# A change to a kernel

A Trainium2 kernel in raw Bass. Each change is traced through the code before it is run; then its result is given, and at the end why.

## The inputs

From the reference program:

~~~python
D_MODEL = 1024
BATCH = 1
SEQ = 512
DEPTH = 1
DEC_BATCH = 8
DEC_SEQ = 1
PAST_LEN = 512
PAGE_SIZE = 128
D_MIX = D_MODEL
H_A = 6
DK_A = 64
DV_A = 64
CHUNK_A = 64
H_B = 6
DK_B = 32
DV_B = 64
H_C = 4
DH_C = 64
DILATED_PAIRS = ((128, 1), (512, 4), (2048, 16))
QB_C = 128
QB_B = 128
N_GROUPS = 4
EXPERTS_PER_GROUP = 4
N_EXPERTS = N_GROUPS * EXPERTS_PER_GROUP
TOP_K_IN_GROUP = 2
D_FF_E = 512
PLE_DIM = 256
RMS_EPS = 1e-6
MASK_VALUE = -1e30
COL_SIZES = (H_A * DK_A, H_A * DK_A, H_A * DV_A, H_A * DV_A,
             H_B * 2 * DK_B, H_B * 2 * DK_B, H_B * DV_B,
             H_C * DH_C, H_C * DH_C, H_C * DH_C,
             H_C * DH_C, H_C * DH_C, H_C * DH_C,
             H_C * DH_C, H_C * DH_C, H_C * DH_C)
N_IN = 2 * H_A * DK_A + 2 * H_A * DV_A + 2 * H_B * 2 * DK_B + H_B * DV_B + 3 * len(DILATED_PAIRS) * H_C * DH_C
kernel_name = 'hybrid_hgrn2_diffattn_dilated_hmoe_step'
~~~

The reference program's inputs, by name, type and shape:

~~~text
x_prompt: float32 [1, 512, 1024]
x_sample: float32 [8, 1, 1024]
state_hgrn: float32 [1, 8, 6, 64, 64]
cache_k_diff: float32 [1, 40, 128, 6, 2, 32]
cache_v_diff: float32 [1, 40, 128, 6, 64]
cache_win128: float32 [1, 8, 128, 2, 4, 64]
cache_win512: float32 [1, 8, 512, 2, 4, 64]
cache_win2048: float32 [1, 8, 512, 2, 4, 64]
page_table: int32 [8, 4]
p_prompt: float32 [1, 1, 512, 256]
p_sample: float32 [1, 8, 1, 256]
norm_mix: float32 [1, 1024]
w_in: float32 [1, 1024, 4992]
hgrn_lb_logits: float32 [1, 384]
hgrn_norm: float32 [1, 64]
diff_lambda: float32 [1, 4, 32]
diff_norm: float32 [1, 64]
w_out: float32 [1, 1024, 1024]
norm_ffn: float32 [1, 1024]
router_group_w: float32 [1, 1024, 4]
router_group_b: float32 [1, 4]
router_expert_w: float32 [1, 1024, 16]
router_expert_b: float32 [1, 16]
moe_w_gate: float32 [1, 16, 1024, 512]
moe_w_up: float32 [1, 16, 1024, 512]
moe_w_down: float32 [1, 16, 512, 1024]
norm_ple: float32 [1, 1024]
ple_w_gate: float32 [1, 1024, 1024]
ple_w_proj: float32 [1, 256, 1024]
norm_final: float32 [1024]
~~~

## The kernel

This version passes the check below. Parts that the changes do not touch are left out, as marked.

~~~python
import numpy as np
import concourse.bass as bass
from concourse import mybir
from contextlib import ExitStack
F32 = mybir.dt.float32
BF16 = mybir.dt.bfloat16
I32 = mybir.dt.int32
U8 = mybir.dt.uint8
ALU = mybir.AluOpType
ACT = mybir.ActivationFunctionType
AX = mybir.AxisListType
P = 128
D = 1024
DC = D // P
SEQ = 512
NT = SEQ // P
NS = 8
NTOK = SEQ + NS
# ... lines 19 to 26 left out
NG = 3
WIN = (128, 512, 512)
DIL = (1, 4, 16)
NEG = -1e30
EPS = 1e-6
NGRP = 4
EPG = 4
NE = 16
FF = 512
FC = FF // P
PLE = 256
PC = PLE // P
MAXT = NE + (2 * NTOK - NE) // P
CAPW = FF * DC * 2 + D * FC
BIG = 1e30
SCALE_A = 64 ** -0.5
SCALE_B = 32 ** -0.5
SCALE_C = 64 ** -0.5
LAM_INIT = 0.8 - 0.6
LEVELS = 7
BIGT = 1e9
LN_SPLIT = 2.0 ** -63
C_COL = 7 * SLAB
def tile_rows(i):
    return P if i < NT else NS
PART = 2
PE_STEPS = ("lev_mm", "kt", "h_out", "h_state", "dst_v", "dst_o")
H_SHARE = 1.6
D_SHARE = 1.7
NEW_FILL = 4
ORDER = (0, 1, 2, 4, 5, 6, 7, 9, 11, 8, 10, 12, 3)
Q_LAG, Q_EVERY = 11, 5
C_PACE = dict(dec_wt=3, dec_v=2)
KR_EARLY = 4
RO_EVERY = 10
def projection_units():
    units = []
    for s in ORDER:
        col = s * SLAB
        if s < 7:
            kinds = ("FM", "FM", "TM", "TM", "FM", "FM", "TM")[s]
            if kinds == "FM":
                units += [("FM", s, c * P, P, (s, c)) for c in range(3)]
            else:
                units += [("TM", s, 0, SLAB, (s, i)) for i in range(NT)]
        else:
            g, half = divmod(col - C_COL, 768)
            if half == 0:
                units += [("FM", s, c * P, P, (7 + g, c)) for c in range(3)]
            else:
                units += [("FM", s, 0, P, (7 + g, 3))]
                units += [("TM", s, P, 2 * P, (7 + g, i)) for i in range(NT)]
        units.append(("SM", s, 0, SLAB, None))
        units[-1], units[-2] = units[-2], units[-1]
    out = []
    for n, un in enumerate(units):
        out.append(un)
        if n and units[n - 1][0] == "SM":
            out.append(("SS", units[n - 1][1], 0, SLAB, None))
    if out[-1][0] == "SM":
        out.append(("SS", out[-1][1], 0, SLAB, None))
    return out
def unit_marks(units):
    last = {sl: max(u for u in range(len(units)) if units[u][1] == sl and units[u][0] != "SS") for sl in range(NSLAB)}
    summed = {units[u][1]: u for u in range(len(units)) if units[u][0] == "SS"}
    return last, summed
def dilated_units():
    out = [("res", x, c) for x in range(NT) for c in range(2)]
    return out + [("band", x, c) for x in range(NT) for c in range(2)]
def unit_keys(n):
    kind, x, _ = dilated_units()[n]
    return 2 if kind == "res" or x else 1
def schedule(units):
    last, summed = unit_marks(units)
    steps, todo = [], [(u, c, c + PART) for u, un in enumerate(units) for c in ((0,) if un[0] == "SS" else range(0, DC, PART))]
    def project_one():
        u, c0, c1 = todo.pop(0)
        steps.append(("proj", u, c0, c1))
        at = ORDER.index(units[u][1])
        if u == last[units[u][1]] and c1 == DC and at + 2 < NSLAB:
            steps.append(("slab", at + 2))
            if at < 8:
                steps.extend([("copy", 1 + x, at) for x in range(2)])
            elif at < 10:
# ... lines 111 to 114 left out
    def weave(seq, share):
        owed = 0
        for st in seq:
            steps.append(st)
# ... lines 119 to 125 left out
    steps.append(("samp_t",))
    project(last[1] + 2)
    steps.append(("act_fn",))
    project(last[1] + 4)
    steps.append(("log_f",))
    project(max(last[2], summed[2]))
    steps.append(("state_in",))
    h = []
    nlev = NT * LEVELS
    j = 0
    h += [("lev_d", 0), ("lev_e", 0)]
    for i in range(NT):
        h += [("io_a", i), ("lev_mm", i, 0), ("io_b", i)]
        for l in range(1, LEVELS + 1):
            j = i * LEVELS + l - 1
            if j + 1 < nlev:
                h += [("lev_d", j + 1), ("lev_e", j + 1)]
            h += [("lev_q", j), ("lev_cp", i, l - 1), ("lev_mm", i, l)]
            if l == 3:
                h.append(("kt", i))
        h += [("lev_cp", i, LEVELS), ("h_out", i), ("h_state", i)]
    weave(h, H_SHARE)
    weave([("dst_v", b) for b in range(NS)] + [("dst_new",)], 0.3)
    for _ in range(NEW_FILL):
        project_one()
    steps.append(("dst_o",))
    steps.append(("state_out",))
    project(last[6])
    nd = NT * HB
    d = []
    for n in range(nd + 2):
        if n < nd:
            d.append(("d_s", n))
        if 1 <= n <= nd:
            d.append(("d_t", n - 1))
        if n >= 2:
# ... lines 162 to 174 stand in the diff
    keys, at_q = [("dec_q", b) for b in range(NS)], None
    fresh = True
    stop = len(units)
    owed = 0
    for k, st in enumerate(d):
        steps.append(st)
        owed += D_SHARE
        while todo and todo[0][0] < stop and owed >= 1:
            project_one()
            owed -= 1
        if at_q is None and todo[0][0] > summed[11]:
            at_q = k + Q_LAG
            steps += [("q_out",), ("cached", 0, 0), ("cached", 1, 0)]
        if at_q is not None and keys and k >= at_q:
            b = keys[0][1]
            steps.append(keys.pop(0))
            steps.append(("cached", b + 2, 0) if b + 2 < NS else ("cached", b + 2 - NS, 1))
            at_q = k + Q_EVERY
        if fresh and (not todo or todo[0][0] > summed[12]):
            fresh = False
            steps.append(("dec_new",))
    project(stop - 1)
    for _, b in keys:
        steps += [("dec_q", b), ("cached", b + 2, 0) if b + 2 < NS else ("cached", b + 2 - NS, 1)]
    if fresh:
        steps.append(("dec_new",))
    free, ro, n_ro, owed, open_ = 0, 0, 0, 0, True
    for k, st in enumerate(c):
        steps.append(st)
        if todo:
            project_one()
# ... lines 206 to 210 left out
        if not todo and k == ro:
            steps.append(("gate_mul",))
        if not todo and k > ro and (k - ro) % RO_EVERY == 2 and (k - ro) // RO_EVERY < NT:
            steps.append(("ro", (k - ro) // RO_EVERY))
            n_ro += 1
        if side and not todo and k >= free:
            steps.append(side.pop(0))
            kind = steps[-1]
            if kind[0] == "dec_v" and kind[1] % 2 and kind[1] // 2 + 2 < NS:
                steps.append(("cached", kind[1] // 2 + 2, 1))
            free = k + C_PACE.get(kind[0], 1)
    for kind in side:
        steps.append(kind)
        if kind[0] == "dec_v" and kind[1] % 2 and kind[1] // 2 + 2 < NS:
            steps.append(("cached", kind[1] // 2 + 2, 1))
    steps.append(("dec_out",))
    steps += [("ro", i) for i in range(n_ro, NT)]
    late = [("krows", u) for u in range(KR_EARLY, n_kr)]
    for i in range(NT):
        steps += [("mt", i)] + late[:1]
        late = late[1:]
        if i == 0:
            steps.append(("dec_join",))
    return steps + late + [("dec_sum",), ("ro", NT)]
def key_row_units():
    out = []
    for i in range(NT):
        out.append((i, (1, 2)))
    return out + [(i, None) for i in range(NT)] + [(NT - 1, (0,))]
def hybrid_kernel(nc, a, o):
    ctx = ExitStack()
    with ctx:
# ... lines 243 to 252 left out
        cF = EXPERT[:, at0:at0 + 12 * SEQ].rearrange("p (g q t) -> p g q t", g=NG, q=4)
        at0 += 12 * SEQ
# ... lines 255 to 267 left out
        S = EXPERT[:, at0:at0 + SLAB].rearrange("p (c n) -> p c n", c=3)
# ... lines 269 to 277 left out
        XM = sb("XM", [P, NT + 1, D])
# ... lines 279 to 283 left out
        dF_ = sb("dF", [P, 6 * SEQ])
# ... lines 285 to 287 left out
        wk = sb("wk", [P, 2, 3 * SEQ])
        work, work2 = wk[:, 0], wk[:, 1]
        PT = sb("PT", [P, 2, SEQ])
        ident = sb("ident", [P, P])
        ones = sb("ones", [P, P])
        identb = sb("identb", [P, P], BF16)
        mband = sb("mband", [P, 2 * P], BF16)
# ... lines 295 to 303 left out
        ps = ctx.enter_context(nc.psum_tensor("ps", [P, 8, 512], F32))
# ... lines 305 to 321 left out
        part = [kdil[0].rearrange("p g n -> p (g n)")[:, 0:SLAB], work[:, 2 * SEQ:2 * SEQ + SLAB]]
# ... lines 323 to 326 left out
        st0 = 2 * DC * SLAB + 12 * SEQ + 2 * NT * SLAB + (NT + 1) * SLAB + NT * NG * 256
        qrep = [aF_[:, k0:k0 + NQ], EXPERT[:, st0:st0 + NQ]]
        SC = aF_[:, k0 + NQ:k0 + NQ + 96].rearrange("p (g r) -> p g r", g=NG)
        SD = EXPERT[:, 2 * DC * SLAB + 12 * SEQ + 1152:2 * DC * SLAB + 12 * SEQ + 1536].rearrange("p (j r) -> p j r", j=PAGES)
# ... lines 331 to 337 left out
        kst = [[wk[:, k, 2 * SEQ:3 * SEQ] for k in range(2)], [EXPERT[:, z1 + k * SLAB:z1 + (k + 1) * SLAB] for k in range(2)]]
# ... lines 339 to 343 left out
        ds = EXPERT[:, 2 * DC * SLAB + 12 * SEQ:2 * DC * SLAB + 12 * SEQ + NT * SLAB]
# ... lines 345 to 362 left out
        names = """act_seq dve_seq pool_seq cload nload consts rstd_ok xn_ok xt_pe xt_ok gain_pe gain_ok unit_pe unit_ok outs
            tab_ok row_in row_exp samp_t_pe samp_t_ok prep_e prep_f prep_ln prep_ok
            lev_d lev_e lev_q lev_pe lev_cp io_d io_e io_ok kt_pe kt_ok h_out_pe h_out_ok h_st_pe h_st_ok
            d_s_pe d_max d_exp d_a d_t_pe d_t_ok d_o_pe d_o_ok c_s_pe c_max c_exp c_t_pe c_t_ok c_o_pe c_o_ok res_ok res_st res_ld mg_d mg_e
# ... lines 367 to 372 left out
        S_ = {n: sem(n) for n in names}
# ... lines 374 to 389 left out
        wflat = wk[:].rearrange("p a n -> p (a n)")
# ... lines 391 to 420 left out
        before = take(4, 4)
        place = [take(4) for _ in range(2)]
# ... lines 423 to 425 left out
        eq = [take(T5 * 5, 4) for _ in range(2)]
# ... lines 427 to 429 left out
        gm, gs, gw, e2, w1, w2 = (take(T5) for _ in range(6))
        t4 = take(T5, 4)
        m12, ek, rk, xk, qk, tk, mk = (take(2 * T5) for _ in range(7))
        q4 = take(2 * T5, 4)
        n4 = take(NE, 4)
        nx, incl, exc = (take(NE) for _ in range(3))
# ... lines 436 to 443 left out
        idxc = [take(1, dt=I32) for _ in range(2)]
# ... lines 445 to 454 left out
        plp_, prow, pTt = [], [], []
        for base, n_rows in ((z0, PP_EARLY), (CAPW + DC * FF, T5 - PP_EARLY)):
            plp_.append(EXPERT[:, base:base + PC * D].rearrange("p (c n) -> p c n", c=PC))
            base += PC * D
            prow += [EXPERT[:, base + k * PLE:base + (k + 1) * PLE] for k in range(n_rows)]
            base += n_rows * PLE
            pTt.append([EXPERT[:, base + k * PLE:base + (k + 1) * PLE].rearrange("p (c t) -> p c t", c=PC) for k in range(2)])
        assert base + 2 * PLE <= CAPW + 2 * DC * FF
        SEQ_P = (0, NT, 1, 2, 3)
        PG_AT = {(0, 0): 1, (0, 1): 2, (2, 0): 3, (1, 1): 4, (2, 1): 5, (3, 0): 6, (3, 1): 7, (4, 0): 8, (4, 1): 9}
        junk = wflat[:, 2 * D:3 * D]
        xflat = xT[:].rearrange("p c t -> p (c t)")
        pproj = [xflat[:, k * D:(k + 1) * D] for k in range(NT)] + [samp_[:, N_IN - D:N_IN]]
        assert off[0] <= N_IN - D
        ybuf = [[aflat[:, k * D:(k + 1) * D] for k in range(2)], [aflat[:, (2 + k) * D:(3 + k) * D] for k in range(2)]]
        UNITS = projection_units()
        NU = len(UNITS)
        LASTU, SUMU = unit_marks(UNITS)
        STEPS = schedule(UNITS)
        H_END = STEPS.index(("state_out",))
        LATER = {UNITS[st[1]][1] for st in STEPS[H_END:] if st[0] == "proj" and UNITS[st[1]][0] == "SM" and st[2] == 0}
        PART0_LAST = max(SUMU[sl] for sl in range(NSLAB) if sl not in LATER)
        CU = dilated_units()
        NCU = len(CU)
        xflat0 = xT[:].rearrange("p c t -> p (c t)")
        CW = 256 + 2 * HC
        assert NT * CW <= DC * NTOK - NS * SLAB
        resid = xflat0[:, 0:NT * CW].rearrange("p (r n) -> p r n", r=NT)
        res_d = dram("res_d", [SEQ, CW])
        resn = fst[:, 0:32].rearrange("p (i n) -> p i n", i=NT)
        bst = fst[:, 32:64].rearrange("p (i n) -> p i n", i=NT)
# ... lines 486 to 491 stand in the diff
        KR_ALL = [16 * sum(KR_DMAS[k::2]) for k in range(2)]
        KR_FIRST = [16 * sum(KR_DMAS[k:KR_EARLY:2]) for k in range(2)]
        WO_AT = {(0, 0): 1, (0, 1): 2, (1, 0): 3, (1, 1): 4, (2, 0): 5, (NT, 0): 6, (2, 1): 7, (3, 0): 8, (3, 1): 9}
        WO_ALL = 9
        KPER = 2 * PAGES // 2 + NG
        Q_STORES = 16 * 10
        block = ctx.enter_context(nc.Block())
        def f2(ap, n):
            return ap.unsqueeze(2).to_broadcast([ap.shape[0], ap.shape[1], n])
        def rows_of(buf, i):
            return buf[:, :, i * P:(i + 1) * P]
        @block.sync
        def _(sp):
            for i in range(NT + 1):
                src = a["x_prompt"][0, i * P:(i + 1) * P, :] if i < NT else a["x_sample"].rearrange("b t d -> (b t) d")
                sp.dma_start(XM[0:tile_rows(i), i, :], src).then_inc(xload[i], 16)
            w = a["w_in"][0].rearrange("(c p) n -> p c n", p=P)
            wins = [a["cache_win128"], a["cache_win512"], a["cache_win2048"]]
            outs = [0]
            def out(dst, src):
                outs[0] += 1
                sp.dma_start(dst, src).then_inc(S_["outs"], 16)
            def load_slab(at):
                if at >= 2:
                    sp.wait_ge(S_["unit_pe"], 1 + LASTU[ORDER[at - 2]])
                sl = ORDER[at]
                sp.dma_start(slab[at % 2], w[:, :, sl * SLAB:(sl + 1) * SLAB]).then_inc(slabload[at % 2], 16)
            def copy(g, b):
                n = WIN[g] - 1
                out(o["win_sample"][g][0, b, 0:n].rearrange("r k h d -> (r k h d)").rearrange("(a n) -> a n", a=16),
                    wins[g][0, b, 1:n + 1].rearrange("r k h d -> (r k h d)").rearrange("(a n) -> a n", a=16))
# ... lines 523 to 546 left out
            def cached(b, kv):
# ... lines 548 to 550 left out
                elif kv == 1 and b < 2:
                    sp.wait_ge(S_["kused"], NS - 1 + b)
                elif kv == 1:
# ... lines 554 to 567 left out
            def outputs():
# ... lines 569 to 576 left out
                for i in range(NT):
                    out(o["v_diff_prompt"][0, 0, i * P:(i + 1) * P].rearrange("t h d -> t (h d)"), bvT[:, i])
                    for g in range(NG):
                        lo = i * P - (SEQ - WIN[g])
# ... lines 581 to 652 left out
        def _(pool):
# ... lines 654 to 661 left out
            seq(g.memset(identb[:], 0.0))
            seq(g.memset(ident[:], 0.0))
            g.affine_select(out=identb[:], in_=identb[:], compare_op=ALU.not_equal, fill=1.0, base=0,
                            pattern=[[-1, P]], channel_multiplier=1).then_inc(S_["consts"], 1)
            g.affine_select(out=ident[:], in_=ident[:], compare_op=ALU.not_equal, fill=1.0, base=0,
# ... lines 667 to 673 left out
            seq(g.memset(mband[:], 0.0))
            seq(g.affine_select(out=mband[:, 0:P], in_=mband[:, 0:P], compare_op=ALU.is_ge, fill=NEG, base=0,
                                pattern=[[1, P]], channel_multiplier=-1))
            g.affine_select(out=mband[:, P:2 * P], in_=mband[:, P:2 * P], compare_op=ALU.is_ge, fill=NEG, base=0,
# ... lines 678 to 698 left out
            def krows(u):
# ... lines 700 to 706 left out
                for k, g in enumerate(groups):
                    lo = i * P - (SEQ - WIN[g])
# ... lines 709 to 711 left out
            def c_pv(n):
# ... lines 713 to 721 left out
            does = dict(krows=krows, c_pv=c_pv)
# ... lines 723 to 762 left out
        def _(act):
# ... lines 764 to 774 left out
            for i in range(NT + 1):
# ... lines 776 to 779 left out
                s.activation(rstd[0:r, i:i + 1], ssq[0:r, i:i + 1], ACT.Exp, scale=-0.5).then_inc(S_["rstd_ok"], 1)
# ... lines 781 to 789 left out
            s.activation(lb, lb, ACT.Exp).then_inc(S_["row_exp"], 1)
            act.wait_ge(S_["row_in"], 3)
            s.activation(tmp[:, 0:2], tmp[:, 0:2], ACT.Exp).then_inc(S_["row_exp"], 1)
            def proj(u, k0, k1):
# ... lines 794 to 805 left out
                elif kind == "SS":
                    src, dst = src[0:NS, 0:SLAB], samp[:, sl * SLAB:(sl + 1) * SLAB]
                elif kind == "TM":
# ... lines 809 to 811 left out
                else:
                    g, c = at
                    if g < 2:
                        dst = aF[:, g, c, 0:SEQ]
                    elif g < 7:
# ... lines 817 to 822 left out
            def samp_t():
                act.wait_ge(S_["samp_t_pe"], 1)
                s.activation(aF[:, 0:2, :, SEQ:NTOK].rearrange("p a c t -> p (a c) t"),
# ... lines 826 to 833 left out
            def log_f():
                s.preload_act_table_set("natural_log")
                for c in range(3):
                    act.wait_ge(S_["prep_f"], c + 1)
                    fb = wk[:].rearrange("p a n -> p (a n)")[:, c * NTOK:(c + 1) * NTOK]
# ... lines 839 to 845 left out
            def lev_e(j):
# ... lines 847 to 849 left out
                s.activation(Dv[:, :, 1], Dv[:, :, 1], ACT.Exp)
                s.activation(Dv[:, :, 0], Dv[:, :, 0], ACT.Exp, scale=-1.0).then_inc(S_["lev_e"], 1)
            def io_a(i):
# ... lines 853 to 855 left out
                s.activation(work2[:, 768:1152].rearrange("p (c t) -> p c t", c=3), rows_of(bF, i), ACT.Exp)
                s.activation(work2[:, 1152:1536], work2[:, 1152:1536], ACT.Exp, scale=-1.0).then_inc(S_["io_e"], 1)
# ... lines 858 to 865 left out
                s.activation(XM[:, i, 0:SLAB].rearrange("p (c e v) -> p c e v", c=3, e=2),
                             ps[:, 6, 0:SLAB].rearrange("p (c e v) -> p c e v", c=3, e=2),
                             ACT.Copy).then_inc(S_["h_out_ok"], 1)
            def d_s(n):
                act.wait_ge(S_["d_max"], n + 1)
                if n == 0:
                    act.wait_ge(S_["s_new"], 1)
                K = (n // HB + 1) * P
                if n >= 2:
                    act.wait_ge(S_["d_t_pe"], n - 1)
                for m in range(2):
                    last = s.activation(wk[:, n % 2, m * SEQ:m * SEQ + K], ps[:, 2 + 2 * (n % 2) + m, 0:K], ACT.Exp,
                                        bias=negm[:, 2 * (n % 2) + m:2 * (n % 2) + m + 1],
                                        accum_out=den[:, 2 * (n % 2) + m:2 * (n % 2) + m + 1])
                last.then_inc(S_["d_exp"], 1)
            def d_t(n):
                K = (n // HB + 1) * P
                act.wait_ge(S_["d_t_pe"], n + 1)
                if n >= 2:
                    act.wait_ge(S_["d_o_pe"], n - 1)
                s.activation(PT[:, n % 2, 0:K], ps[:, 6, 0:K], ACT.Copy).then_inc(S_["d_t_ok"], 1)
            def d_pv(n):
                i, h = divmod(n, HB)
                if h == HB - 1:
                    act.wait_ge(S_["d_o_pe"], n + 1)
                    s.activation(XM[:, i, SLAB:2 * SLAB], ps[:, 7, 0:SLAB], ACT.Copy).then_inc(S_["d_o_ok"], 1)
            def stats(n):
                kind, x, c = CU[n]
                if kind == "res":
                    return resid[:, x, 256 + 2 * c:258 + 2 * c], resid[:, x, 260 + 2 * c:262 + 2 * c]
                return bst[:, x, 2 * c:2 * c + 2], bst[:, x, HC + 2 * c:HC + 2 * c + 2]
# ... lines 897 to 909 stand in the diff
                N = 2 * unit_keys(n) * P
                act.wait_ge(S_["c_t_pe"], n + 1)
                if n >= 2:
                    act.wait_ge(S_["c_o_pe"], n - 1)
                else:
                    act.wait_ge(S_["d_o_pe"], NT * HB)
                s.activation(PT[:, n % 2, 0:N], ps[:, 6, 0:N], ACT.Copy).then_inc(S_["c_t_ok"], 1)
            def c_pv(n):
                kind, x, c = CU[n]
                if kind == "res" and c == 1:
                    act.wait_ge(S_["c_o_pe"], n + 1)
                    s.activation(resid[:, x, 0:256], ps[:, 7, 0:256],
                                 ACT.Copy).then_inc(S_["res_ok"], 1)
                if kind == "band" and c == 1:
                    act.wait_ge(S_["mg_d"], x + 1)
                    g_ = mgw[x % 2]
                    s.activation(g_[:, 0:2 * HC], g_[:, 0:2 * HC], ACT.Exp).then_inc(S_["mg_e"], 1)
            def krows(u):
                i, groups = KU[u]
                act.wait_ge(S_["kr_pe"], u + 1)
                if u >= 2:
                    act.wait_ge(kr_out[u % 2], 16 * sum(KR_DMAS[u % 2:u:2]))
                if u == KR_EARLY:
                    act.wait_ge(S_["ot_pe"], 2)
                stage = kst[u >= KR_EARLY][u % 2]
                w = SLAB if groups is None else 256 * len(groups)
                s.activation(stage[:, 0:w], ps[:, u % 2, 0:w], ACT.Copy).then_inc(S_["kr_ok"], 1)
            def dec_soft():
                act.wait_ge(S_["row_ok"], 1)
                s.activation(RD, RD, ACT.Exp, bias=st96[:, 0:1], accum_out=st96[:, 1:2])
                s.activation(RC, RC, ACT.Exp, bias=st32[:, 0:1], accum_out=st32[:, 1:2]).then_inc(S_["row_exp"], 1)
# ... lines 941 to 944 left out
            def dst_v(b):
                if b == 0:
                    act.wait_ge(S_["h_st_ok"], NT)
                    act.wait_ge(S_["h_out_pe"], NT)
                    s.activation(fex, bF[:, :, SEQ:NTOK], ACT.Exp).then_inc(S_["row_exp"], 1)
            def ro(i):
# ... lines 951 to 953 left out
                s.activation(q, q, ACT.Exp, scale=-0.5).then_inc(S_["ro_e"], 1)
# ... lines 955 to 960 left out
            does = dict(proj=proj, samp_t=samp_t, act_fn=act_fn, log_f=log_f, gate_fn=gate_fn, lev_e=lev_e, io_a=io_a, kt=kt, h_out=h_out, d_s=d_s,
                        d_t=d_t, d_pv=d_pv, c_s=c_s, c_t=c_t, c_pv=c_pv, krows=krows, dec_soft=dec_soft, dst_v=dst_v,
# ... lines 963 to 967 left out
            def inv_rms(i, sem_name):
# ... lines 969 to 972 left out
                s.activation(rstd[0:r, i:i + 1], ssq[0:r, i:i + 1], ACT.Exp, scale=-0.5).then_inc(S_[sem_name], 1)
# ... lines 974 to 1008 left out
            s.activation(t4, t4, ACT.Exp).then_inc(S_["gexp"], 1)
            act.wait_ge(S_["rt_e"], 2)
            s.activation(e2, e2, ACT.Exp).then_inc(S_["gexp"], 1)
# ... lines 1012 to 1051 left out
            def rms(p, ready, sem_name):
# ... lines 1053 to 1057 left out
                s.activation(rstd[0:r, i:i + 1], ssq[0:r, i:i + 1], ACT.Exp, scale=-0.5).then_inc(S_[sem_name], 1)
# ... lines 1059 to 1099 left out
        def _(dve):
# ... lines 1101 to 1130 left out
            seq(v.tensor_reduce(sel4, ident[:].rearrange("p (a n) -> p n a", a=4)[:, 0:NS, :], AX.X, ALU.add))
            v.tensor_copy(xS[:, :, 0:NS], xT[:, :, SEQ:NTOK]).then_inc(S_["xt_ok"], 1)
# ... lines 1133 to 1146 left out
            v.tensor_reduce(tmp[:, 0:2], small[:, 320:384].rearrange("p (a d) -> p a d", a=2), AX.X,
# ... lines 1148 to 1173 left out
            def act_fn():
# ... lines 1175 to 1178 left out
                for c in range(3):
                    fb = wk[:].rearrange("p a n -> p (a n)")[:, c * NTOK:(c + 1) * NTOK]
# ... lines 1181 to 1184 left out
            def log_f():
                for c in range(3):
                    fb = wk[:].rearrange("p a n -> p (a n)")[:, c * NTOK:(c + 1) * NTOK]
# ... lines 1188 to 1230 left out
            def lev_cp(i, l):
# ... lines 1232 to 1235 left out
                for e in range(2):
                    att = work2[:, e * SLAB:(e + 1) * SLAB].rearrange("p (c t) -> p c t", c=3)
                    src = ps[:, 2 + 2 * (k % 2) + e, 0:SLAB].rearrange("p (c t) -> p c t", c=3)
                    if l == 0:
                        last = v.tensor_tensor(att, src, ident[:].unsqueeze(1).to_broadcast([P, 3, P]), ALU.mult)
# ... lines 1241 to 1262 left out
                    dve.wait_ge(S_["h_out_pe"], i + 1)
                    seq(v.tensor_tensor(Sadd, src, bm, ALU.mult))
                    seq(v.tensor_tensor(S, S, f2(ebl, P), ALU.mult))
                    v.tensor_tensor(S, S, Sadd, ALU.add).then_inc(S_["h_st_ok"], 1)
                else:
                    dve.wait_ge(S_["consts"], 5)
                    v.tensor_tensor(S, src, bm, ALU.mult).then_inc(S_["h_st_ok"], 1)
                dve.wait_ge(S_["h_st_ok"], i + 1)
            def d_s(n):
                if n:
                    weigh(n - 1)
                K = (n // HB + 1) * P
                dve.wait_ge(S_["d_s_pe"], n + 1)
                if n >= 2:
                    dve.wait_ge(S_["d_exp"], n - 1)
                v.tensor_reduce(negm[:, 2 * (n % 2):2 * (n % 2) + 2], ps[:, 2 + 2 * (n % 2):4 + 2 * (n % 2), 0:K],
                                AX.X, ALU.max, negate=True).then_inc(S_["d_max"], 1)
            def d_t(n):
                if n == NT * HB - 1:
                    weigh(n)
            def weigh(n):
                K = (n // HB + 1) * P
                dve.wait_ge(S_["d_exp"], n + 1)
                r = rec[:, 2 * (n % 2):2 * (n % 2) + 2]
                W = wk[:, n % 2, :]
                seq(v.reciprocal(r, den[:, 2 * (n % 2):2 * (n % 2) + 2]))
                seq(v.tensor_scalar(r[:, 1:2], r[:, 1:2], nlam, None, ALU.mult))
                seq(v.tensor_scalar(W[:, 0:K], W[:, 0:K], r[:, 0:1], None, ALU.mult))
                v.scalar_tensor_tensor(out=W[:, 0:K], in0=W[:, SEQ:SEQ + K], scalar=r[:, 1:2], in1=W[:, 0:K],
                                       op0=ALU.mult, op1=ALU.add).then_inc(S_["d_a"], 1)
            def c_s(n):
                kind, x, c = CU[n]
# ... lines 1295 to 1301 stand in the diff
                if kind == "res" or c == 0:
                    return
                g_ = mgw[x % 2]
                if x == 0:
                    dve.wait_ge(S_["res_ld"], 32)
                dve.wait_ge(S_["c_exp"], n + 1)
                dve.wait_ge(S_["c_max"], n + 1)
                both = g_[:, 0:2 * HC].rearrange("p (a h) -> p a h", a=2)
                top, tot = g_[:, 8:12], g_[:, 12:16]
                seq(v.tensor_tensor(top, resn[:, x, 0:HC], bst[:, x, 0:HC], ALU.min))
                v.tensor_tensor(g_[:, 0:HC], top, bst[:, x, 0:HC], ALU.subtract)
                v.tensor_tensor(g_[:, HC:2 * HC], top, resn[:, x, 0:HC], ALU.subtract).then_inc(S_["mg_d"], 1)
                dve.wait_ge(S_["mg_e"], x + 1)
                v.tensor_tensor(g_[:, 16:20], g_[:, 0:HC], bst[:, x, HC:2 * HC], ALU.mult)
                seq(v.tensor_tensor(tot, g_[:, HC:2 * HC], resn[:, x, HC:2 * HC], ALU.mult))
                seq(v.tensor_tensor(tot, tot, g_[:, 16:20], ALU.add))
                seq(v.reciprocal(tot, tot))
                seq(v.tensor_tensor(both, both, tot.unsqueeze(1).to_broadcast([P, 2, HC]), ALU.mult))
                out = XM[:, x, 2 * SLAB:D]
                seq(v.tensor_tensor(out.rearrange("p (h d) -> p h d", h=HC), out.rearrange("p (h d) -> p h d", h=HC),
                                    f2(g_[:, HC:2 * HC], 64), ALU.mult))
                dve.wait_ge(S_["c_o_pe"], n + 1)
                for h in range(HC):
                    last = v.scalar_tensor_tensor(out=out[:, 64 * h:64 * h + 64],
                                                  in0=ps[:, 7, 64 * h:64 * h + 64],
                                                  scalar=g_[:, h:h + 1], in1=out[:, 64 * h:64 * h + 64],
                                                  op0=ALU.mult, op1=ALU.add)
                last.then_inc(S_["c_o_ok"], 1)
            samp3 = samp[:, C_COL:].rearrange("b (g s n) -> b g s n", g=NG, s=3)
            def dec_new():
                dve.wait_ge(S_["unit_ok"], SUMU[12] + 1)
                seq(v.tensor_reduce(hms, ident[0:96, 0:96].rearrange("p (b r) -> p r b", b=NS), AX.X, ALU.add))
                seq(v.tensor_reduce(mB, ident[0:96, 0:96].rearrange("p (b r) -> p b r", b=NS), AX.X, ALU.add))
                seq(v.tensor_reduce(hsel, ident[0:32, 0:32].rearrange("p (b r) -> p r b", b=NS), AX.X, ALU.add))
                seq(v.tensor_reduce(mC, ident[0:32, 0:32].rearrange("p (b r) -> p b r", b=NS), AX.X, ALU.add))
                seq(v.tensor_reduce(st96[:, 3:4], hms.rearrange("p (h m) -> p m h", m=2)[:, 1:2, :], AX.X, ALU.add))
# ... lines 1338 to 1341 left out
                seq(v.tensor_reduce(snd, dcst[:, 0:SLAB].rearrange("p (r d) -> p r d", d=32), AX.X, ALU.add))
                for g in range(NG):
                    seq(v.tensor_tensor(dcst[:, 0:256], samp3[:, g, 0], samp3[:, g, 1], ALU.mult))
                    seq(v.tensor_reduce(snc[:, g], dcst[:, 0:256].rearrange("p (r d) -> p r d", d=64), AX.X, ALU.add))
                seq(v.tensor_tensor(MD.rearrange("p (b r) -> p b r", b=NS), snd.unsqueeze(1).to_broadcast([NS, NS, 12]),
                                    f2(ident[0:NS, 0:NS], 12), ALU.mult))
                for g in range(NG):
                    last = v.tensor_tensor(MC[:, g], snc[:, g].unsqueeze(1).to_broadcast([NS, NS, HC]),
                                           f2(ident[0:NS, 0:NS], HC), ALU.mult)
                last.then_inc(S_["dec_row"], 1)
            def dec_q(b):
                kp, kd = kpage[b % 2], kdil[b % 2]
                dve.wait_ge(S_["bq_ok"], b + 1)
                v.tensor_reduce(SD[:, :, 12 * b:12 * b + 12], kp.rearrange("p j (r d) -> p j r d", d=32), AX.X, ALU.add)
                v.tensor_reduce(SC[:, 0:2, 4 * b:4 * b + 4], kd[:, 0:2].rearrange("p g (r d) -> p g r d", d=64),
                                AX.X, ALU.add)
                v.tensor_reduce(SC[0:32, 2, 4 * b:4 * b + 4], kd[0:32, 2].rearrange("p (r d) -> p r d", d=64), AX.X,
                                ALU.add).then_inc(S_["kused"], 1)
            def dec_soft():
# ... lines 1361 to 1365 left out
                v.tensor_reduce(st96[:, 0:1], RD, AX.X, ALU.max, negate=True)
                v.tensor_reduce(st32[:, 0:1], RC, AX.X, ALU.max, negate=True).then_inc(S_["row_ok"], 1)
# ... lines 1368 to 1378 left out
            def dec_wt():
                dve.wait_ge(S_["bq_ok"], NS + 1)
                dve.wait_ge(S_["dec_pe"], 2)
                for j in range(PAGES):
                    v.tensor_reduce(ADz[:, j, :, 0:HB],
                                    ps[:, 0, j * 96:(j + 1) * 96].rearrange("p (b h m) -> p b h m", b=NS, m=2), AX.X, ALU.add)
# ... lines 1385 to 1387 left out
                v.tensor_reduce(anew[:, 0:6], ps[0:NS, 1, 128:140].rearrange("p (h m) -> p h m", m=2), AX.X, ALU.add)
# ... lines 1389 to 1400 left out
            def dst_v(b):
# ... lines 1402 to 1406 left out
                for e in range(2):
                    h = slice(64 * e, 64 * e + 64)
                    last = v.tensor_tensor(stK[h, b], vb[h, :, e],
                                           f2(kF[h, :, SEQ + b], 64), ALU.mult)
                last.then_inc(S_["kv_ok"], 1)
            def dst_new():
# ... lines 1413 to 1418 left out
                seq(v.tensor_tensor(Qz, id8.rearrange("p (b e) -> p b e", b=NS).unsqueeze(1).to_broadcast([P, 3, NS, NS]),
                                    qF[:, :, SEQ:NTOK].unsqueeze(3).to_broadcast([P, 3, NS, NS]), ALU.mult))
# ... lines 1421 to 1443 left out
            def ro(i):
# ... lines 1445 to 1451 left out
                X = XM[:, i, 0:2 * SLAB]
                sq = rosq
                X3 = X.rearrange("p (h v) -> p h v", h=12)
                seq(v.tensor_tensor(sq, X, X, ALU.mult))
                v.tensor_reduce(q, sq.rearrange("p (h v) -> p h v", h=12), AX.X, ALU.add).then_inc(S_["ro_sq"], 1)
                dve.wait_ge(S_["ro_e"], i + 1)
                seq(v.tensor_tensor(X3, X3, f2(q, 64), ALU.mult))
                v.tensor_tensor(X[:, 0:SLAB], X[:, 0:SLAB], gT[:, i], ALU.mult)
# ... lines 1460 to 1480 left out
            does = dict(act_fn=act_fn, log_f=log_f, gate_fn=gate_fn, lev_d=lev_d, lev_q=lev_q, lev_cp=lev_cp, io_a=io_a, io_b=io_b, h_state=h_state,
                        d_s=d_s, d_t=d_t, c_s=c_s, c_pv=c_pv, dec_new=dec_new, dec_q=dec_q, dec_soft=dec_soft, dec_norm=dec_norm, gate_mul=gate_mul,
# ... lines 1483 to 1561 left out
            v.tensor_reduce(rs, G, AX.X, ALU.add)
            seq(v.tensor_reduce(cs, G.rearrange("p s e f -> p s f e"), AX.X, ALU.add))
# ... lines 1564 to 1578 left out
            def pick(out, values):
                seq(v.tensor_tensor(twice, O4, values, ALU.mult))
                seq(v.tensor_reduce(out, t12, AX.X, ALU.add))
            seq(v.tensor_reduce(gm, gl, AX.X, ALU.max))
# ... lines 1583 to 1589 left out
            seq(v.tensor_reduce(nx, n4, AX.X, ALU.add))
# ... lines 1591 to 1595 left out
            seq(v.tensor_reduce(qk, q4, AX.X, ALU.add))
# ... lines 1597 to 1607 left out
            seq(v.tensor_reduce(tabf[:, NE:MAXT], xcmp, AX.X, ALU.add))
# ... lines 1609 to 1622 left out
            seq(v.tensor_reduce(gs, t4, AX.X, ALU.add))
# ... lines 1624 to 1672 left out
            def gate_columns(p):
# ... lines 1674 to 1680 left out
                elif p >= 2:
# ... lines 1682 to 1706 left out
        def _(pe):
# ... lines 1708 to 1710 left out
            t.transpose(ps[:, 7, 0:27], work2[0:27, 0:P], ident[0:27, 0:27]).then_inc(S_["gain_pe"], 1)
            for i in range(NT + 1):
# ... lines 1713 to 1716 left out
                for c in range(DC):
                    last = t.transpose(ps[:, 2 * (i % 2) + c // 4, (c % 4) * P:(c % 4) * P + r],
                                       XM[0:r, i, c * P:(c + 1) * P], ident[0:r, 0:r])
                last.then_inc(S_["xt_pe"], 1)
            pe.wait_ge(S_["xt_ok"], 2 * (NT + 1) + 1)
            def proj(u, k0, k1):
# ... lines 1723 to 1729 left out
                for c in range(k0, k1):
                    if kind == "FM":
                        last = t.matmul(ps[:, u % 2, :], W_[:, c, c0:c0 + w], xT[:, c, 0:SEQ],
                                        start=(c == 0), stop=(c == DC - 1))
                    elif kind == "TM":
                        i = at[1]
                        rows_ = cols(xT[:, c, 0:SEQ])[:, i] if at[0] > 7 else xT[:, c, i * P:(i + 1) * P]
                        last = t.matmul(ps[:, u % 2, 0:w], rows_,
                                        W_[:, c, c0:c0 + w], start=(c == 0), stop=(c == DC - 1))
                    elif kind == "SM":
# ... lines 1740 to 1745 left out
            def samp_t():
                pe.wait_ge(S_["unit_ok"], SUMU[1] + 1)
                for c in range(6):
                    last = t.transpose(ps[:, 2, 8 * c:8 * c + 8], samp[:, c * P:(c + 1) * P], ident[0:NS, 0:NS])
# ... lines 1750 to 1768 left out
            def kt(i):
# ... lines 1770 to 1772 left out
                for c in range(3):
                    last = t.transpose(ps[:, 7, c * P:(c + 1) * P], work2[:, 1152 + c * P:1152 + (c + 1) * P], ident[:])
# ... lines 1775 to 1795 left out
            def d_s(n):
                i, h = divmod(n, HB)
                K = (i + 1) * P
# ... lines 1799 to 1805 left out
                for m in range(2):
                    r = slice(64 * e + 32 * m, 64 * e + 32 * m + 32)
                    t.matmul(ps[:, 2 + 2 * (n % 2) + m, 0:K], dF[r, 0, c, i * P:(i + 1) * P], dF[r, 1, c, 0:K],
                             start=True, stop=False)
                for m in range(2):
                    last = t.matmul(ps[:, 2 + 2 * (n % 2) + m, i * P:K], identb[:], mband[:, P:2 * P],
                                    start=False, stop=True)
                last.then_inc(S_["d_s_pe"], 1)
            def d_t(n):
                i = n // HB
                pe.wait_ge(S_["d_a"], n + 1)
                if n >= 1:
                    pe.wait_ge(S_["d_t_ok"], n)
                else:
                    pe.wait_ge(S_["s_o_ok"], 1)
                for k in range(i + 1):
                    last = t.transpose(ps[:, 6, k * P:(k + 1) * P], wk[:, n % 2, k * P:(k + 1) * P], ident[:])
                last.then_inc(S_["d_t_pe"], 1)
            def d_pv(n):
                i, h = divmod(n, HB)
                pe.wait_ge(S_["d_t_ok"], n + 1)
                if h == 0:
                    if i:
                        pe.wait_ge(S_["d_o_ok"], i)
                    else:
                        pe.wait_ge(S_["h_st_ok"], NT)
                for k in range(i + 1):
                    last = t.matmul(ps[:, 7, h * 64:h * 64 + 64], PT[:, n % 2, k * P:(k + 1) * P],
                                    bvT[:, k, h * 64:h * 64 + 64], start=(k == 0), stop=(k == i))
                last.then_inc(S_["d_o_pe"], 1)
            def c_s(n):
                kind, x, c = CU[n]
                K = unit_keys(n) * P
# ... lines 1839 to 1855 stand in the diff
                pe.wait_ge(S_["c_exp"], n + 1)
                if n:
                    pe.wait_ge(S_["c_t_ok"], n)
                else:
                    pe.wait_ge(S_["d_t_ok"], NT * HB)
                nk = unit_keys(n)
# ... lines 1862 to 1868 stand in the diff
                pe.wait_ge(S_["c_t_ok"], n + 1)
                if n == 0:
                    pe.wait_ge(S_["d_o_ok"], NT)
                elif c == 0 and kind == "res":
                    pe.wait_ge(S_["res_ok"], x)
                elif c == 0 and x == 0:
                    pe.wait_ge(S_["res_ok"], NT)
                elif c == 0:
                    pe.wait_ge(S_["c_o_ok"], x)
                nk = unit_keys(n)
                for e in range(2):
                    h = 2 * c + e
                    to = ps[:, 7, h * 64:h * 64 + 64]
                    for k in range(nk):
                        vals = cvT[:, 1 + k, x] if kind == "res" else cvT[:, 0, x + 1 - nk + k]
                        last = t.matmul(to, PT[:, n % 2, (e * nk + k) * P:(e * nk + k + 1) * P],
                                        vals[:, h * 64:h * 64 + 64], start=(k == 0), stop=(k == nk - 1))
                last.then_inc(S_["c_o_pe"], 1)
            def krows(u):
                i, groups = KU[u]
                if u == 0:
                    pe.wait_ge(S_["row_ok"], 1)
                elif u == KR_EARLY:
                    pe.wait_ge(S_["pv_ok"], 2 * NS)
                    pe.wait_ge(S_["row_exp"], 6)
                elif u >= 2:
                    pe.wait_ge(S_["kr_ok"], u - 1)
                if groups is None:
                    blocks = [dF[:, 1, c, i * P:(i + 1) * P] for c in range(3)]
                else:
                    blocks = [cF[:, g, 2 + c, i * P:(i + 1) * P] for g in groups for c in range(2)]
                for k, b in enumerate(blocks):
                    last = t.transpose(ps[:, u % 2, k * P:(k + 1) * P], b, ident[:])
                last.then_inc(S_["kr_pe"], 1)
            def dec_soft():
# ... lines 1904 to 1906 left out
                for j in range(PAGES):
                    t.transpose(ps[0:96, 0, j * P:(j + 1) * P], SD[:, j, :], ident[:])
                t.transpose(ps[0:32, 1, 0:P], SC[:, 0, :], ident[:])
                t.transpose(ps[0:32, 1, P:2 * P], SC[:, 1, :], ident[:])
                t.transpose(ps[0:32, 1, 2 * P:2 * P + 32], SC[0:32, 2, :], ident[0:32, 0:32])
# ... lines 1912 to 1916 left out
            def dec_wt():
                pe.wait_ge(S_["dec_row"], 2)
                pe.wait_ge(S_["kr_ok"], KR_EARLY)
                for j in range(PAGES):
                    t.transpose(ps[:, 0, j * 96:(j + 1) * 96], RD[:, j * P:(j + 1) * P], ident[0:96, 0:96])
                t.transpose(ps[:, 1, 0:32], RC[:, 0:P], ident[0:32, 0:32])
                t.transpose(ps[:, 1, 32:64], RC[:, P:2 * P], ident[0:32, 0:32])
                t.transpose(ps[0:32, 1, 64:96], RC[:, 2 * P:2 * P + 32], ident[0:32, 0:32])
# ... lines 1925 to 1928 left out
            def dst_v(b):
# ... lines 1930 to 1932 left out
                elif b >= 2:
                    pe.wait_ge(S_["kv_ok"], b - 1)
                t.matmul(ps[:, 6 + b % 2, 0:SLAB], ident[0:NS, b:b + 1].to_broadcast([NS, P]),
# ... lines 1936 to 1976 left out
            def mt(i):
# ... lines 1978 to 1980 left out
                if i == 0:
                    pe.wait_ge(S_["c_exp"], NCU)
                    pe.wait_ge(S_["res_st"], 16 * NT)
                elif i == NT:
                    pe.wait_ge(S_["dec_done"], 1)
                elif i >= 2:
                    pe.wait_ge(S_["mt_ok"], i - 1)
                b = MT_BANK[i]
                for c in range(DC):
                    last = t.transpose(ps[:, b + c // 4, (c % 4) * P:(c % 4) * P + r], XM[0:r, i, c * P:(c + 1) * P],
                                       ident[0:r, 0:r])
                last.then_inc(S_["mt_pe"], 1)
            does = dict(proj=proj, samp_t=samp_t, lev_mm=lev_mm, kt=kt, h_out=h_out, h_state=h_state, d_s=d_s,
                        d_t=d_t, d_pv=d_pv, c_s=c_s, c_t=c_t, c_pv=c_pv, krows=krows, dec_soft=dec_soft,
# ... lines 1995 to 1998 left out
            def rows_to_columns(src, r, bank):
                for c in range(DC):
                    last = t.transpose(ps[:, bank + c // 4, (c % 4) * P:(c % 4) * P + r], src[0:r, c * P:(c + 1) * P],
                                       ident[0:r, 0:r])
# ... lines 2003 to 2072 left out
            def pcolumns(i):
# ... lines 2074 to 2080 left out
                for c in range(PC):
                    last = t.transpose(ps[:, 2 + i % 2, c * P:c * P + r], prow[i][0:r, c * P:(c + 1) * P], ident[0:r, 0:r])
# ... lines 2083 to 2127 left out
            def products(j1, b):
                pe.wait_ge(S_["h_ok"], j1)
                for c in range(FC):
                    last = t.transpose(ps[:, 2 + 2 * b, c * P:(c + 1) * P], hb[b][:, c * P:(c + 1) * P], ident[:])
# ... lines 2132 to 2250 left out
~~~

## The check

Each version is built for the chip and then run in the instruction-level simulator with its race detector on. The run must end, and the outputs must be finite and agree with the reference within bounds. A version can fail by a data race, a semaphore race, a deadlock, NaN or inf, wrong values, a read of memory that it has not written, or a refusal by the build. The simulator fills memory that was never written with NaN and refuses most reads of bytes that still belong to an earlier tile.

## Change 1, to the kernel above

~~~diff
--- before.py
+++ after.py
@@ -162,13 +162,13 @@
             d.append(("d_pv", n - 2))
     c = []
     nc_ = 4 * NT
-    for n in range(nc_ + 2):
+    for n in range(nc_ + 3):
         if n < nc_:
             c.append(("c_s", n))
-        if 1 <= n <= nc_:
-            c.append(("c_t", n - 1))
-        if n >= 2:
-            c.append(("c_pv", n - 2))
+        if 2 <= n <= nc_ + 1:
+            c.append(("c_t", n - 2))
+        if n >= 3:
+            c.append(("c_pv", n - 3))
     n_kr = len(key_row_units())
     side = [("dec_soft",), ("krows", 0), ("dec_norm",)] + [("krows", u) for u in range(1, KR_EARLY)] + [("dec_wt",)]
     side += [("dec_v", u) for u in range(2 * NS)]
@@ -486,6 +486,8 @@
         mgw = [fst[:, 64 + 24 * k:88 + 24 * k] for k in range(2)]
         def cols(ap):
             return ap.rearrange("p (s r) -> p r s", r=4)
+        cwk = [wk[:, n % 2, (n // 2) * SEQ:(n // 2 + 1) * SEQ].rearrange("p (e k) -> p e k", e=2) for n in range(4)]
+        cps = [ps[:, 2 + n, :].rearrange("p (e k) -> p e k", e=2) for n in range(4)]
         MT_BANK = [2, 4, 2, 4, 0]
         KU = key_row_units()
         KR_DMAS = [len(gs_ or (0,)) for _, gs_ in KU]
@@ -897,13 +899,13 @@
             def c_s(n):
                 K = unit_keys(n) * P
                 act.wait_ge(S_["c_max"], n + 1)
-                if n < 2:
+                if n < 4:
                     act.wait_ge(S_["d_t_pe"], NT * HB)
                 else:
-                    act.wait_ge(S_["c_t_pe"], n - 1)
+                    act.wait_ge(S_["c_t_pe"], n - 3)
                 nm, dn = stats(n)
                 for e in range(2):
-                    last = s.activation(wk[:, n % 2, e * 2 * P:e * 2 * P + K], ps[:, 2 + 2 * (n % 2) + e, 0:K], ACT.Exp,
+                    last = s.activation(cwk[n % 4][:, e, 0:K], cps[n % 4][:, e, 0:K], ACT.Exp,
                                         bias=nm[:, e:e + 1], accum_out=dn[:, e:e + 1])
                 last.then_inc(S_["c_exp"], 1)
             def c_t(n):
@@ -1295,7 +1297,7 @@
                 K = unit_keys(n) * P
                 dve.wait_ge(S_["c_s_pe"], n + 1)
                 nm = resid[:, x, 256 + 2 * c:258 + 2 * c] if kind == "res" else bst[:, x, 2 * c:2 * c + 2]
-                v.tensor_reduce(nm, ps[:, 2 + 2 * (n % 2):4 + 2 * (n % 2), 0:K], AX.X, ALU.max,
+                v.tensor_reduce(nm, cps[n % 4][:, :, 0:K], AX.X, ALU.max,
                                 negate=True).then_inc(S_["c_max"], 1)
             def c_pv(n):
                 kind, x, c = CU[n]
@@ -1839,17 +1841,17 @@
                 if n == 0:
                     pe.wait_ge(S_["unit_ok"], max(LASTU[12], SUMU[12]) + 1)
                     pe.wait_ge(S_["d_exp"], NT * HB)
-                elif n >= 2:
-                    pe.wait_ge(S_["c_exp"], n - 1)
+                elif n >= 4:
+                    pe.wait_ge(S_["c_exp"], n - 3)
                 own = slice(x * P, (x + 1) * P)
                 for g in ((1, 2) if kind == "res" else (0,)):
                     for e in range(2):
                         r = slice(64 * e, 64 * e + 64)
-                        to = ps[:, 2 + 2 * (n % 2) + e, (g - 1) * P:g * P] if g else ps[:, 2 + 2 * (n % 2) + e, 0:K]
+                        to = cps[n % 4][:, e, (g - 1) * P:g * P] if g else cps[n % 4][:, e, 0:K]
                         keys = cF[r, g, 2 + c, own] if g else cF[r, g, 2 + c, (x + 1) * P - K:(x + 1) * P]
                         t.matmul(to, cF[r, g, c, own], keys, start=(g < 2), stop=False)
                 for e in range(2):
-                    last = t.matmul(ps[:, 2 + 2 * (n % 2) + e, 0:K], identb[:],
+                    last = t.matmul(cps[n % 4][:, e, 0:K], identb[:],
                                     mres[:] if kind == "res" else mband[:, 2 * P - K:2 * P], start=False, stop=True)
                 last.then_inc(S_["c_s_pe"], 1)
             def c_t(n):
@@ -1862,7 +1864,7 @@
                 for e in range(2):
                     for k in range(nk):
                         last = t.transpose(ps[:, 6, (e * nk + k) * P:(e * nk + k + 1) * P],
-                                           wk[:, n % 2, e * 2 * P + k * P:e * 2 * P + (k + 1) * P], ident[:])
+                                           cwk[n % 4][:, e, k * P:(k + 1) * P], ident[:])
                 last.then_inc(S_["c_t_pe"], 1)
             def c_pv(n):
                 kind, x, c = CU[n]
~~~

### Trace

1. Hunks, in the diff's order.
 - `schedule`: the c loop runs 19 trips instead of 18; `c_t` lags `c_s` by 2 and `c_pv` by 3.
 - New names `cwk` (four 512-column slices of `wk`, viewed as [2, 256]) and `cps` (banks 2..5, each viewed as [2, 256]).
 - ACT `c_s`: waits on `d_t_pe` for n < 4, else on `c_t_pe` >= n-3; reads `cps[n % 4]`, writes `cwk[n % 4]`.
 - DVE `c_s`: the max reads `cps[n % 4][:, :, 0:K]`.
 - PE `c_s`: waits on `c_exp` >= n-3 for n >= 4; scores and mask go to `cps[n % 4]`.
 - PE `c_t`: transposes read `cwk[n % 4]`.

2. Schedule. `nc_` is 16. Trip 0: c_s 0. Trip 1: c_s 1. Trip 2: c_s 2, c_t 0. Trip 3: c_s 3, c_t 1, c_pv 0. Trip 10: c_s 10, c_t 8, c_pv 7. Trip 17: c_t 15, c_pv 14. Trip 18: c_pv 15. Each kind occurs 16 times and the total stays 48 steps, so side work keyed on `k` still has the same range. Lines 206 to 210 key something on this loop and are left out.

3. `cwk` space. n = 0 is `wk[:, 0, 0:512]`, n = 1 is `wk[:, 1, 0:512]`, n = 2 is `wk[:, 0, 512:1024]`, n = 3 is `wk[:, 1, 512:1024]`. Each row of `wk` has 1536 columns, so all are in bounds. `kst[0]` and `part[1]` use columns from 1024 up. Does `weigh` still read 512:1024 when c_s 2 writes it? ACT c_s for n < 4 waits for `d_t_pe` >= 24; PE's d_t 23 waited for `d_a` >= 24, which is incremented by the last `weigh`. That wait covers both 512-column halves.

4. `cwk` reuse. ACT c_s 4 waits for `c_t_pe` >= 1, so unit 0's transposes are complete. c_s 10 waits for >= 7 (unit 6), and c_s 15 for >= 12 (unit 11). The counts fit four slots exactly.

5. PSUM reuse between engines. PE c_s 0 waits for `d_exp` >= 24; the differential softmax's exps have left banks 2..5 by then, and each of them waited for its `d_max`. c_s 1, 2, 3 follow on the same queue into banks 3, 4, 5. c_s 4 waits for `c_exp` >= 1, so ACT has read bank 2; that exp waited for `c_max` >= 1, so DVE has too. c_s 15 waits for `c_exp` >= 12, unit 11, bank 5. Later, `mt(0)` waits for `c_exp` >= `NCU`. Cross-engine use of these banks is ordered.

6. Can the longer lag deadlock? PE c_s 3 needs no new exp. c_t 1 needs `c_exp` >= 2 and `c_t_ok` >= 1; ACT c_t 0 stands in trip 2 and needs `c_t_pe` >= 1, from PE in trip 2. ACT c_s 4 needs PE c_t 0, two trips earlier. At band unit 9, DVE `c_pv` waits for `c_o_pe` >= 10 in trip 12; PE before it needs `c_exp` up to 11 for c_t 10, and DVE issued c_s 12 earlier in that trip. ACT's `mg_e` follows `mg_d`. No cycle shows among the printed lines.

7. `PT` has two slots. ACT c_t 2 waits for `c_o_pe` >= 1, and PE c_pv 0 is in trip 3, before c_t 2 in trip 4. Bank 6 is guarded by `c_t_ok` >= n. Both waits remain sufficient with the new lag.

8. Accumulation flags in the new layout. Before, e = 0 and e = 1 had separate banks. Now both heads lie in one bank, columns 0:256 and 256:512. Does each head's `start=(g < 2)` still leave the other alone? The Trainium skill's PSUM page says a first matmul clears the written bits of the whole 2 KiB bank over the quadrants written, leaving data, and a later non-first matmul overwrites where bits are clear. Trace "res", n = 0, bank 2, all 128 output partitions:
 - g=1, e=0, start: bank cleared, columns 0:128 hold head 0's scores, bits set.
 - g=1, e=1, start: bits of the whole bank cleared, columns 256:384 written and set. Columns 0:128 keep data with bits clear.
 - g=2, e=0, no start: columns 128:256 overwritten, set.
 - g=2, e=1, no start: columns 384:512 overwritten, set.
 - mask, e=0, `start=False`, columns 0:256: columns 128:256 add the mask; columns 0:128 have clear bits, so the mask overwrites the g=1 scores.
 - mask, e=1: both halves add correctly.
So group 1's scores for the even head are lost.

9. Band unit n = 8, x = 0, K = 128, bank 2: e=0 start writes 0:128; e=1 start clears the bits; the e=0 mask overwrites 0:128 with `mband[:, 128:256]`. At n = 15, K = 256, bank 5, all 256 columns of e=0 become pure mask. No line restores the bits. Heads 0 and 2 thus lose all band scores in every unit.

10. What do the numbers become? A mask gives allowed keys 0 and forbidden ones -1e30. Every query has its own position allowed, so the negated max is finite and the denominators are positive. The merge in DVE `c_pv` stays finite. Heads 0 and 2 take uniform weights over the band, and group-1 logits of 0 in "res". Those values enter `XM[:, x, 2 * SLAB:D]` and the later layers. No NaN arises here.

11. Another suspicion in the same lines: e=0 uses rows 0:64 and e=1 rows 64:128, now into the same bank back to back. The PSUM page says writes from different row tiles into one bank and quadrant can collide on hardware. Both are on the TensorE queue, whose matmuls complete in program order; whether the race detector reports this pair, the Trainium skill does not say. It is a possible alternative, as a bank conflict.

12. Operand forms. The DVE max reads [128, 2, K] of one bank into a [P, 2] output; ACT reads [128, K] from PSUM into SBUF; each matmul output is at most 256 fp32 in one bank. All are legal, and space does not grow.

13. Weighing. The written-bit loss occurs in all 16 units on every schedule, and the simulator follows those bits. On a chip, by the PSUM page, it yields finite, badly wrong attention for half the dilated heads. The row-tile collision ranks second, since its detection is uncertain. The run should end and then disagree with the reference.

Verdict before the run: it gives wrong values (chance of passing: 3 in 100).

### Result

The version failed with a data race.

~~~text
PsumBankConflict: PSUM bank conflict (core 0): PE WRITE(ps) and the earlier PE WRITE(ps) both use PSUM bank 2, partitions 0-31, and nothing orders them: the earlier instruction is PE instruction #1079 and engine PE is only synchronized with PE instructions through #1069. PSUM collision: two Tensor Engine matmuls from different row tiles (stationary operands at SBUF partitions 0 and 64, tiling mode 64x128) write the same PSUM bank quadrant (partitions 0-127 and 0-127) without ordering. The PE array runs different row tiles of one tiling mode concurrently; on trn2 this is NRT error 1004 (PSUM_COLLISION) at 4 or more fp32 columns per matmul and silently wrong sums at 1-2 columns.
Prior Instruction I-5425 :  PE Matmult wait:S[d_exp]>=24 out=[dt.float32@ps_set+1024:[[4096, 128], [1, 128]]] in=[dt.float32@EXPERT_set+9216:[[24576, 64], [1, 128]], dt.float32@EXPERT_set+8192:[[24576, 64], [1, 128]]] start_tensor_calc=True stop_tensor_calc=False tile_size=(64, 128) tile_position=(0, 0) 
Current Instruction I-5426 :  PE Matmult out=[dt.float32@ps_set+1280:[[4096, 128], [1, 128]]] in=[dt.float32@EXPERT_set+1582080:[[24576, 64], [1, 128]], dt.float32@EXPERT_set+1581056:[[24576, 64], [1, 128]]] start_tensor_calc=True stop_tensor_calc=False tile_size=(64, 128) tile_position=(64, 0) 
~~~

## Trying a fix

Step 11: I-5425 at row tile 0 and I-5426 at row tile 64 both write bank 2 (columns 0 and 256), unordered. Step 8's bit loss sits behind it. A repair must finish head 0, mask included, before head 1 starts; one bank per head would cost the four slots.

~~~diff
--- before.py
+++ after.py
@@ -361,5 +361,5 @@
         dcst = ds[0:8, 768:768 + SLAB]
         osum, csum = ps[0:NS, 6, 0:SLAB], ps[0:NS, 7, 256:512]
-        names = """act_seq dve_seq pool_seq cload nload consts rstd_ok xn_ok xt_pe xt_ok gain_pe gain_ok unit_pe unit_ok outs
+        names = """act_seq dve_seq pool_seq cload nload consts rstd_ok xn_ok xt_pe xt_ok gain_pe gain_ok unit_pe unit_ok outs c_even
             tab_ok row_in row_exp samp_t_pe samp_t_ok prep_e prep_f prep_ln prep_ok
             lev_d lev_e lev_q lev_pe lev_cp io_d io_e io_ok kt_pe kt_ok h_out_pe h_out_ok h_st_pe h_st_ok
@@ -1845,13 +1845,16 @@
                     pe.wait_ge(S_["c_exp"], n - 3)
                 own = slice(x * P, (x + 1) * P)
-                for g in ((1, 2) if kind == "res" else (0,)):
-                    for e in range(2):
-                        r = slice(64 * e, 64 * e + 64)
+                for e in range(2):
+                    r = slice(64 * e, 64 * e + 64)
+                    if e:
+                        pe.wait_ge(S_["c_even"], n + 1)
+                    for g in ((1, 2) if kind == "res" else (0,)):
                         to = cps[n % 4][:, e, (g - 1) * P:g * P] if g else cps[n % 4][:, e, 0:K]
                         keys = cF[r, g, 2 + c, own] if g else cF[r, g, 2 + c, (x + 1) * P - K:(x + 1) * P]
                         t.matmul(to, cF[r, g, c, own], keys, start=(g < 2), stop=False)
-                for e in range(2):
                     last = t.matmul(cps[n % 4][:, e, 0:K], identb[:],
                                     mres[:] if kind == "res" else mband[:, 2 * P - K:2 * P], start=False, stop=True)
+                    if e == 0:
+                        last.then_inc(S_["c_even"], 1)
                 last.then_inc(S_["c_s_pe"], 1)
             def c_t(n):
~~~

The mask matmul of head 0 raises `c_even`, and TensorE waits for n + 1 before row tile 64 enters the bank, so the two row tiles are ordered. Head 0's sums are closed before head 1's start clears the written bits, which keeps the data. Unit n + 4 is ordered by `c_exp`. The cost is one more semaphore; the remaining risk is a left-out line that uses columns 512 to 1023 of `wk`, or one that depends on the old lag. Chance of passing: 77 in 100.

The patched version passed the check.

The run confirms that head 1's matmuls, waiting on `c_even`, no longer meet head 0's in one bank, and that the longer lag passes with four slots; the patched version was not run on a chip. It cures the fault and gives up the overlap of the two heads' row tiles in every unit. The regrouping by head, which answers step 8, and the wait were not tested apart, so neither alone is proven. The "must" before the patch is too strong. As far as the written bits go, with the start flag kept only on the first matmul of head 0 in the bank, head 1 would find its bits clear and overwrite, and head 0's mask could come later; the two row tiles would still have to be ordered.

## Why change 1 failed

The rule is on the Trainium skill's PSUM page: TensorE writes from different row tiles of one tiling mode into one bank and quadrant collide unless something orders them. Before the change, `ps[:, 2 + 2 * (n % 2) + e, ...]` gave each head its own bank. A run on a chip would meet the fault: the page measured error 1004 for such pairs at 4 or more columns, and each of these matmuls writes 128 or more.

The trace in hindsight. Step 11 found the very pair and then played it down: "whose matmuls complete in program order". Order of completion does not prevent overlap. The TensorE page has row tiles running concurrently, starting about 4 ns apart. Step 11 cited the rule as one that "can collide on hardware" and did not apply it as certain; the printed `r`, `cps` and consecutive matmuls were enough to do so. The check's list does not name bank conflicts; the run reported this one as a data race. Step 13 then ranked it second, although the pair comes before the mask matmul at which any value is lost. Its forecast that the run would end and then disagree with the reference did not hold: the version failed with the report of this pair, and no wrong value was shown.

Step 10 assumed that `mres` leaves each query's own key allowed, but the lines that fill `mres` are not printed.

Step 8's second fault, the e = 1 `start` clearing e = 0's bits, follows from the PSUM page, but no run showed it. The patched version still has two starts per bank and unit, the second after e = 0's mask.

To carry over. When a change packs outputs of matmuls of one tiling mode whose operands start at different partitions (0 and 64 here) into one PSUM bank and quadrant, treat them as concurrent row tiles that collide unless a wait or an explicit drain orders them. Queue order and disjoint columns do not separate them, so check this as well as the written bits.
